# A change to a kernel

A Trainium2 kernel in raw Bass. Each change is traced through the code before it is run; then its result is given, and at the end why.

## The inputs

From the reference program:

~~~python
D_MODEL = 1024
BATCH = 1
SEQ = 512
DEPTH = 2
DEC_BATCH = 1
DEC_SEQ = 32
PAST_LEN = 512
CHUNK = 64
HEAD_DIM = 64
A_HEADS = 4
A_V = 2 * HEAD_DIM
A_WIDTH = A_HEADS * A_V
B_HEADS = 8
B_WIDTH = B_HEADS * HEAD_DIM
BAND_CHUNKS = 8
BAND_PAST = BAND_CHUNKS * CHUNK
BAND_KEYS = BAND_PAST + CHUNK
REL_CLIP = 128
T5_BUCKETS = 32
T5_MAX_DIST = 128
Q_BLOCK = 128
AB_IN = 3 * A_WIDTH + 3 * B_WIDTH
AB_OUT = A_WIDTH + B_WIDTH
AB_SPLITS = (A_WIDTH, 2 * A_WIDTH, 3 * A_WIDTH, 3 * A_WIDTH + B_WIDTH, 3 * A_WIDTH + 2 * B_WIDTH)
C_HEADS = 4
C_INNER = D_MODEL
C_HEAD_DIM = C_INNER // C_HEADS
C_CONV = 4
C_IN = 2 * C_INNER + 2 * C_HEADS
MLSTM_CHUNK = CHUNK
N_EXPERTS = 64
TOP_K = 8
D_EXPERT = 256
D_SHARED = 256
ROUTE_SCALE = 2.5
MOE_BLOCK = 64
N_AB = (DEPTH + 1) // 2
N_C = DEPTH // 2
EPS = 1e-6
kernel_name = 'hybrid_stream_diffattn_band_mlstm_moe_step'
~~~

The reference program's inputs, by name, type and shape:

~~~text
x_prompt: float32 [1, 512, 1024]
x_sample: float32 [1, 32, 1024]
c_prompt: float32 [1, 1024]
c_sample: float32 [1, 1024]
cache_a_k: float32 [1, 1, 512, 4, 2, 64]
cache_a_v: float32 [1, 1, 512, 4, 128]
cache_b_k: float32 [1, 1, 512, 8, 64]
cache_b_v: float32 [1, 1, 512, 8, 64]
state_c_mem: float32 [1, 1, 4, 256, 256]
state_c_norm: float32 [1, 1, 4, 256]
state_c_max: float32 [1, 1, 4]
state_c_conv: float32 [1, 1, 3, 1024]
norm_g: float32 [2, 2, 1024]
w_mod: float32 [2, 1024, 6144]
b_mod: float32 [2, 6144]
t5_bias: float32 [32, 4]
ab_w_in: float32 [1, 1024, 3072]
ab_qk_g: float32 [1, 4, 64]
ab_lambda: float32 [1, 4, 64]
ab_head_g: float32 [1, 128]
ab_rel_bias: float32 [1, 257, 8]
ab_w_out: float32 [1, 1024, 1024]
c_w_in: float32 [1, 1024, 2056]
c_b_if: float32 [1, 2, 4]
c_conv_w: float32 [1, 4, 1024]
c_conv_b: float32 [1, 1024]
c_w_qkv: float32 [1, 3, 4, 256, 256]
c_head_g: float32 [1, 1024]
c_skip: float32 [1, 1024]
c_w_out: float32 [1, 1024, 1024]
router_w: float32 [2, 1024, 64]
router_b: float32 [2, 64]
exp_w1: float32 [2, 64, 1024, 256]
exp_w3: float32 [2, 64, 1024, 256]
exp_w2: float32 [2, 64, 256, 1024]
sh_w1: float32 [2, 1024, 256]
sh_w3: float32 [2, 1024, 256]
sh_w2: float32 [2, 256, 1024]
~~~

## The kernel

This version passes the check below. Parts that the changes do not touch are left out, as marked.

~~~python
from contextlib import ExitStack
import concourse.bass as bass
import concourse.mybir as mybir
import numpy as np
F32, I32, U32 = mybir.dt.float32, mybir.dt.int32, mybir.dt.uint32
ALU = mybir.AluOpType
ACT = mybir.ActivationFunctionType
AX = mybir.AxisListType.X
P = 128
D = 1024
KT = D // P
TP, TS = 512, 32
T = TP + TS
PAST = 512
CH = 64
NE, DE = 64, 256
# ... lines 17 to 19 left out
TW = 640
# ... lines 21 to 24 left out
TH = T // 2
HALVES = [(0, TH, 0), (TH, TH, 512)]
PIECES = [(0, TH, 0, 0), (TH, TP - TH, 512, 0), (TP, TS, 512 + TP - TH, 1)]
def both(tile):
    return tile.rearrange("p (h c) -> p h c", h=2)[:, :, 0:TH]
def halves(row):
    return row.rearrange("p (h c) -> p h c", h=2)
# ... lines 32 to 42 left out
        self.nc, self.I, self.O = nc, ins, outs
        self.ctx = ExitStack()
        self.named, self.sems = 0, []
    def sem(self, name):
        self.named += 1
        self.sems.append(self.nc.alloc_semaphore(name=f"{name}_{self.named}"))
        return self.sems[-1]
# ... lines 50 to 53 left out
    def sb(self, name, shape, ctx=None, dtype=F32):
        self.named += 1
        return (ctx or self.ctx).enter_context(self.nc.sbuf_tensor(f"{name}_{self.named}", shape, dtype))
class Chain:
    def __init__(self, eng, sem):
        self.eng, self.sem, self.n = eng, sem, 0
    def __call__(self, ins):
# ... lines 61 to 67 stand in the diff
def fixed(g):
    nc = g.nc
    g.ps = g.ctx.enter_context(nc.psum_tensor("ps", [P, 4, 1024], F32))
    g.xT = g.sb("xT", [P, KT, T])
    g.hT = g.sb("hT", [P, KT, T])
    g.ident = g.sb("ident", [P, P])
    g.ones = g.sb("ones", [P, P])
    g.halves = g.sb("halves", [P, P])
# ... lines 76 to 81 stand in the diff
    dram = lambda n, s: nc.dram_tensor(n, s, F32, kind="Internal").ap()
    g.bias_rows = dram("bias_rows", [12, RELS])
    g.h_rows, g.y_pairs = dram("h_rows", [T, ROW]), dram("y_pairs", [8 * PAIR_ROWS, D])
def setup(g, early):
    nc, I = g.nc, g.I
# ... lines 87 to 89 left out
    with ExitStack() as c:
        xtok = g.sb("xtok", [P, 5, D], c)
        cT = g.sb("cT", [P, 2, KT], c)
        sc, bmod = g.sc, g.bmod
        slab = g.sb("slab", [P, EARLY, KT, D], c)
# ... lines 95 to 102 left out
        with nc.Block() as block:
# ... lines 104 to 117 left out
            def _(pool):
                step = Chain(pool, consts)
                step(pool.memset(sc[:], 0.0))
                step(pool.memset(g.ident[:], 0.0))
                step(pool.affine_select(out=g.ident[:], in_=g.ident[:], compare_op=ALU.not_equal, fill=1.0, base=0,
# ... lines 123 to 131 left out
                                        base=1 - P, pattern=[[1, P]], channel_multiplier=1))
                step(pool.memset(g.ones[:], 1.0))
                step(pool.memset(g.epsv[:], EPS))
# ... lines 135 to 140 stand in the diff
                act.wait_ge(small_in, 64)
                act.wait_ge(consts, 1)
                for gr in range(2):
                    act.activation(sc[:, :, gr], cT[:, gr, :], ACT.Silu).then_inc(c_ready, 1)
# ... lines 145 to 148 left out
            def _(pe):
                pe.wait_ge(consts, N_CONSTS)
# ... lines 151 to 176 left out
            def _(dve):
# ... lines 178 to 188 left out
                for i in range(EARLY):
                    dve.wait_ge(turn_done, i + 1)
                    mod_bias(g, dve, i, g.ps[:, 1, 512 * i:512 * i + 2 * KT]).then_inc(mod_out, 1)
# ... lines 192 to 200 stand in the diff
        last = pe.matmul(out[32 * q:32 * q + 32], g.sc[:, k, :], row[:, 256 * q:256 * q + 256],
                         start=(k == 0), stop=(k == KT - 1))
    return last
# ... lines 204 to 209 left out
def mod_bias(g, dve, i, turned):
    l, m = divmod(i, 6)
    return dve.tensor_tensor(g.modT[:, l, m], turned.rearrange("p (j c) -> p j c", c=2),
                             g.bmod[:, l, m, :].unsqueeze(2).to_broadcast([P, KT, 2]), ALU.add)
def scale_rows(g, dve, l, s):
    return dve.scalar_tensor_tensor(
        out=g.scaleA[:, l, s], in0=g.modT[:, l, 1 + 3 * s], scalar=1.0,
        in1=g.normg[:, l, s, :].unsqueeze(2).to_broadcast([P, KT, 2]), op0=ALU.add, op1=ALU.mult)
class Norm:
    def __init__(self, g, l, s, std, rstd):
# ... lines 220 to 227 stand in the diff
    act.wait_ge(nm.ss_done, 1)
def norm_squares_dve(g, dve, nm):
    for k in range(0, KT, 2):
        dve.tensor_tensor(g.hT[:, k + 1], g.xT[:, k + 1], g.xT[:, k + 1], ALU.mult).then_inc(nm.odd_done, 1)
        dve.wait_ge(nm.sq_done, k // 2 + 1)
        dve.wait_ge(nm.odd_done, k // 2 + 1)
        dve.tensor_tensor(g.hT[:, k], g.hT[:, k], g.hT[:, k + 1], ALU.add).then_inc(nm.pair_done, 1)
# ... lines 235 to 246 stand in the diff
            act.activation(g.hT[:, k, t0:t0 + n], g.hT[:, k, t0:t0 + n], ACT.Identity,
                           bias=g.modT[:, nm.l, 3 * nm.s, k, gr:gr + 1]).then_inc(nm.h_done, 1)
# ... lines 249 to 259 stand in the diff
    with ExitStack() as c:
        ring, ring_in = a.ring, a.ring_in
        ktok = g.sb("ktok", [P, 2, 512], c)
# ... lines 263 to 269 stand in the diff
        rows = g.sb("rows", [4, RELS], c)
        rrows = g.sb("rrows", [8, RELS], c)
        k_stored = [g.sem("k_stored0"), g.sem("k_stored1")]
        cache_in, v_in, v_stored, rows_out = (g.sem(x) for x in (
            "cache_in", "v_in", "v_stored", "rows_out"))
        prod, slab_used, sq_done, ss_done, std_done, qk_out, vec, gains = (g.sem(x) for x in (
            "prod", "slab_used", "sq_done", "ss_done", "std_done", "qk_out", "vec", "gains"))
# ... lines 277 to 287 left out
        def sums(pe, i):
            pe.wait_ge(sq_done, i + 1)
            if i >= 1:
                pe.wait_ge(std_done, i)
# ... lines 292 to 294 left out
        with nc.Block() as block:
            @block.sync
            def _(sp):
# ... lines 298 to 311 left out
                sp.dma_start(g.bias_rows[0:4, :], rows[:]).then_inc(rows_out, 16)
                sp.dma_start(g.bias_rows[4:12, :], rrows[:]).then_inc(rows_out, 16)
                sp.wait_ge(rows_out, 32)
# ... lines 315 to 320 stand in the diff
                        pe.wait_ge(ring_in[n % 2], 16 * (n // 2 + 1))
                    if i >= 2:
                        pe.wait_ge(raw_out, i - 1)
                        pe.wait_ge(sq_done, i - 1)
                    for k in range(KT):
                        if i == 0:
                            pe.wait_ge(nm.h_done, 2 * k + 2)
                        for t0, m, c0 in HALVES:
                            last = pe.matmul(g.ps[:, i % 2, c0:c0 + m], ring[:, n % 2, k, j * P:(j + 1) * P],
                                             g.hT[:, k, t0:t0 + m], start=(k == 0), stop=(k == KT - 1))
# ... lines 331 to 353 left out
                for i in range(10):
                    ab, tt = divmod(i, 5)
                    t0, m = TILES[tt]
                    if i < 2:
                        pe.wait_ge(std_done, 16)
# ... lines 359 to 376 left out
            def _(act):
                norm_act(g, act, nm)
                for i in range(17):
                    if i < 16:
# ... lines 381 to 383 left out
                        act.activation(halves(sq[:, i % 2]), both(g.ps[:, i % 2]), ACT.Square).then_inc(sq_done, 1)
                        if i >= 2:
                            act.wait_ge(qk_out, i - 1)
                        act.activation(halves(raw[:, i % 2]), both(g.ps[:, i % 2]), ACT.Copy).then_inc(raw_out, 1)
                    if i >= 1:
# ... lines 389 to 391 left out
                        act.activation(halves(std[:, (i - 1) % 2]), both(g.ps[:, 2]), ACT.Sqrt, bias=g.epsv[:],
                                       scale=1.0 / 64).then_inc(std_done, 1)
# ... lines 394 to 417 left out
            def _(dve):
# ... lines 419 to 424 left out
                dve.tensor_copy(rrows[:, 0:256], rel[:, 0:1].to_broadcast([8, 256])).then_inc(row_out, 1)
                dve.tensor_copy(rrows[:, 256:far], rel[:, 0:1].to_broadcast([8, far - 256])).then_inc(row_out, 1)
# ... lines 427 to 429 left out
                for i in range(16):
                    n, j = divmod(i, 4)
                    gain = (qkgs if n % 2 == 0 else qkg)[:, n:n + 1]
                    dve.wait_ge(std_done, i + 1)
# ... lines 434 to 461 left out
def attention(g, a):
    nc, I = g.nc, g.I
    UNITS = [(tt, h) for h in range(12) for tt in (0, 3)] + [(tt, h) for h in range(12) for tt in (1, 2, 4)]
# ... lines 465 to 470 left out
    with ExitStack() as c:
        bias = g.sb("bias", [P, 12, TW], c)
# ... lines 473 to 499 left out
        for i, (tt, h) in enumerate(UNITS):
            first.append(first[-1] + len(maps(h)))
            unit_of += [i] * len(maps(h))
        with nc.Block() as block:
# ... lines 504 to 520 left out
            def _(pool):
                pool.wait_ge(near_in, 16)
                pool.memset(bias[CH:P, :, TW - CH:TW], MASKED).then_inc(masked, 1)
# ... lines 524 to 588 left out
            def _(act):
                def exp(i):
# ... lines 591 to 594 left out
                    for m in range(len(maps(h))):
                        s = first[i] + m
                        act.wait_ge(max_done, s + 1)
                        act.activation(E[0:n, s % SLOTS, 0:w], E[0:n, s % SLOTS, 0:w], ACT.Exp,
                                       bias=neg[0:n, i % 4, m:m + 1], accum_out=rs[0:n, i % 4, m:m + 1]
# ... lines 600 to 624 left out
            def _(dve):
# ... lines 626 to 653 left out
                def finish(i):
                    tt, h = UNITS[i]
                    n, w = TILES[tt][1], width(tt)
                    nm = len(maps(h))
# ... lines 658 to 661 left out
                    if h >= 4:
                        dve.reciprocal(r, rs[0:n, i % 4, 0:nm]).then_inc(p_ready, 1)
# ... lines 664 to 699 left out
def ab_merge(g, a):
    nc, I = g.nc, g.I
    with ExitStack() as c:
        w = g.sb("w", [P, KT, D], c)
        sq = g.sb("sq", [P, 2, 512], c)
# ... lines 705 to 707 left out
        w_in, hg_in, vec, ss_done, std_done, norm_done, ot_done, oa_out, ob_out, hgs = (g.sem(x) for x in (
# ... lines 709 to 711 left out
        with nc.Block() as block:
# ... lines 713 to 717 left out
            def _(dve):
# ... lines 719 to 726 left out
                for tt, (t0, n) in enumerate(TILES):
                    dve.wait_ge(std_done, tt + 1)
# ... lines 729 to 738 left out
            def _(act):
                for tt, (t0, n) in enumerate(TILES):
                    act.wait_ge(ss_done, tt + 1)
                    act.activation(ss[0:n, tt, 4:8], ss[0:n, tt, 0:4], ACT.Sqrt, bias=g.epsv[0:n], scale=1.0 / P
                                   ).then_inc(std_done, 1)
                act.wait_ge(hgs, 1)
                for tt, (t0, n) in enumerate(TILES):
                    act.wait_ge(ot_done, 2 * tt + 1)
                    act.activation(a.oT[:, 0:4, t0:t0 + n], g.ps[:, 0, (tt % 2) * 512:(tt % 2) * 512 + 4 * n].rearrange(
                        "p (j t) -> p j t", j=4), ACT.Copy, scale=hg[:, 1:2]).then_inc(oa_out, 1)
# ... lines 749 to 767 left out
def out_product(g, pe, w, src, xsq, ready=None):
    for j in range(KT):
# ... lines 770 to 778 left out
        if j >= 1:
            pe.wait_ge(g.xsq_done, j)
            square_sum(g, pe, xsq[:, (j - 1) % 2], j - 1).then_inc(g.xsq_used, 1)
    pe.wait_ge(g.xsq_done, KT)
    square_sum(g, pe, xsq[:, (KT - 1) % 2], KT - 1).then_inc(g.xsq_used, 1)
# ... lines 784 to 792 left out
        for t0, n, c0, gr in PIECES:
# ... lines 794 to 802 left out
UNITS = [i for i in range(LAST) for _ in range(SIZES[i])]
NQ = len(UNITS) // 4
# ... lines 805 to 808 left out
NCOL = NQ + NOV + 1
SLOTS, EARLY_SLOTS = 5, 3
ROW = D + NE
NO_ROW = float(1 << 20)
PAIR_ROWS = 1024
assert len(UNITS) % 4 == 0 and NQ % 2 == 0
# ... lines 815 to 822 left out
    return rows
def dispatch(g, l):
    nc, I = g.nc, g.I
# ... lines 826 to 832 stand in the diff
        warm = g.sb("warm", [P, 1], c)
        code = g.sb("code", [P, 5, 8], c)
# ... lines 835 to 848 left out
        eidx, before = g.sb("eidx", [NE, 1], c), g.sb("before", [NE, NE], c)
        pairid = g.sb("pairid", [P, 5, 8], c)
        htok = g.sb("htok", [P, 2, D], c)
        sil, hid = g.sil, g.hid
        lg, lgt, lg_tok, sg, vec, consts, id_col, sched_in = (g.sem(x) for x in (
            "lg", "lgt", "lg_tok", "sg", "vec", "consts", "id_col", "sched_in"))
# ... lines 855 to 858 left out
        code_done, dt_done, own_done, ov_done, eq_done, pos_done, tab_mm, tab_done, rows_done = (g.sem(x) for x in (
            "code_done", "dt_done", "own_done", "ov_done", "eq_done", "pos_done", "tab_mm", "tab_done", "rows_done"))
        ht_done, ht_out, up1, up3, sil_done, hid_done, tables, ov_tables = (g.sem(x) for x in (
# ... lines 862 to 868 stand in the diff
            def _(sp):
                g.first_loads(sp)
                sp.dma_start(sched[:], I["schedule"].to_broadcast([NE, 3, NE])).then_inc(sched_in, 16)
                for tt, (t0, n) in enumerate(TILES):
                    sp.wait_ge(ht_out, 2 * tt + 2)
                    sp.dma_start(g.h_rows[t0:t0 + n, 0:D], htok[0:n, tt % 2]).then_inc(h_stored[tt % 2], 16)
# ... lines 875 to 880 left out
            def _(pool):
# ... lines 882 to 901 left out
                for tt, (t0, n) in enumerate(TILES):
                    pool.dma_start(g.h_rows[t0:t0 + n, D:ROW], z[0:n, tt]).then_inc(gate_stored, 16)
# ... lines 904 to 910 left out
            def _(pe):
                def turn_rows(i):
                    tt, half_row = divmod(i, 2)
                    t0, n = TILES[tt]
                    if i >= 2:
                        pe.wait_ge(ht_out, i - 1)
                    for j in range(4):
                        last = pe.transpose(flat(6 + i % 2)[0:n, j * P:(j + 1) * P],
                                            g.hT[:, half_row * 4 + j, t0:t0 + n], g.ident[:])
                    last.then_inc(ht_done, 1)
                def shared_up(m, w, tile, done, ks):
                    for k in ks:
                        for t0, n, c0 in HALVES:
                            last = pe.matmul(g.ps[:, tile, c0:c0 + n], w[:, k, m * P:(m + 1) * P],
# ... lines 925 to 930 stand in the diff
                    for t0, n, c0 in HALVES:
                        for odd in range(2):
                            last = pe.matmul(g.ps[odd * NE:(odd + 1) * NE, 1, c0:c0 + n], rw[:, k + odd, :],
                                             g.hT[:, k + odd, t0:t0 + n], start=(k == 0), stop=(k == KT - 2))
                    if k < KT - 2:
                        pe.wait_ge(g.w1_in, 16)
                        shared_up(0, w1, 2, up1, [k // 2])
                last.then_inc(lg, 1)
                for i in range(2):
                    turn_rows(i)
                pe.wait_ge(consts, 3)
                pe.wait_ge(lgt, 2)
# ... lines 943 to 979 stand in the diff
                    for j in range(8):
# ... lines 981 to 988 stand in the diff
                norm_act(g, act, nm)
                act.activation(warm[:], g.epsv[:], ACT.Sigmoid)
                act.wait_ge(lg, 1)
                act.activation(lgT[:, 0:TH], g.ps[:, 1, 0:TH], ACT.Copy).then_inc(lgt, 1)
                for i in range(10):
                    if i == 2:
                        act.wait_ge(lg_tok, 1)
                        act.activation(s[:, 0:4], flat(0)[:, 0:4 * NE].rearrange("p (t e) -> p t e", e=NE), ACT.Sigmoid
                                       ).then_inc(sg, 1)
                        act.activation(s[0:TS, 4], flat(0)[0:TS, 4 * NE:5 * NE], ACT.Sigmoid).then_inc(sg, 1)
# ... lines 999 to 1003 left out
                    act.activation(htok[0:n, tt % 2, half_row * 512:half_row * 512 + 512], flat(6 + i % 2)[0:n, :],
                                   ACT.Copy).then_inc(ht_out, 1)
                act.wait_ge(up1, 1)
                act.activation(halves(sil[:]), both(g.ps[:, 2]), ACT.Silu).then_inc(sil_done, 1)
                act.wait_ge(consts, N_IOTAS)
                for tt, (t0, n) in enumerate(TILES):
# ... lines 1010 to 1012 left out
                    for j in range(8):
                        act.activation(colhot[0:n, tt % 2, j], eq[0:n, tt % 2, j], ACT.Copy,
                                       scale=pairid[0:n, tt, j:j + 1]).then_inc(id_col, 1)
                act.wait_ge(up1, 2)
                act.wait_ge(hid_done, 1)
                act.activation(halves(sil[:]), both(g.ps[:, 1]), ACT.Silu).then_inc(sil_done, 1)
            @block.vector
            def _(dve):
# ... lines 1021 to 1026 left out
                dve.wait_ge(sg, 2)
# ... lines 1028 to 1045 left out
                dve.tensor_scalar(diag[:], g.ident[0:NE, 0:NE], key[:, 0:1], None, ALU.mult).then_inc(key_done, 1)
# ... lines 1047 to 1060 left out
                dve.tensor_copy(g.bexp[:, 0:NE], small[0:1, NE:2 * NE]).then_inc(tables, 1)
# ... lines 1062 to 1089 left out
                def hot_places(tt):
# ... lines 1091 to 1093 left out
                    dve.tensor_tensor(poshot[0:n, tt % 2], pos_row[0:n].unsqueeze(1).to_broadcast([n, 8, P]),
                                      posf[0:n, tt].unsqueeze(2).to_broadcast([n, 8, P]), ALU.is_equal
# ... lines 1096 to 1104 left out
                for n, ts, nt in GRID:
                    dve.scalar_tensor_tensor(out=z[0:n, ts], in0=z[0:n, ts], scalar=2.5,
                                             in1=tot[0:n, ts, 1:2].to_broadcast([n, nt, NE]), op0=ALU.mult, op1=ALU.mult
                                             ).then_inc(gate_done, 1)
                dve.wait_ge(ov_done, 1)
                dve.tensor_copy(g.bexp[:, NE:NE + NOV], small[0:1, 0:NOV]).then_inc(ov_tables, 1)
                dve.tensor_copy(g.rounds[:], firsts[0:1, 1:2]).then_inc(ov_tables, 1)
# ... lines 1112 to 1120 stand in the diff
                step(dve.tensor_scalar(pads[:], tab[:], 0.0, NO_ROW, ALU.is_equal, ALU.mult))
                step(dve.scalar_tensor_tensor(out=vals[:], in0=tab[:], scalar=-1.0, in1=pads[:], op0=ALU.add, op1=ALU.add))
# ... lines 1123 to 1131 stand in the diff
def expert_weights(g, l, name, e):
    return g.I[name][l, bass.ds(e, 1)].rearrange("a r n -> (a r) n")
def load_up(g, l, sp, slot, e, done=None):
# ... lines 1135 to 1143 left out
def experts(g, l):
    nc = g.nc
    with ExitStack() as c:
# ... lines 1147 to 1151 left out
        silu, hid, gate = g.sb("silu", [P, DE], c), g.sb("hidq", [P, DE], c), g.sb("gate", [P, 1], c)
# ... lines 1153 to 1155 left out
        turned, hgt, lifted, half_low, lowered, turned_hid, sil_done, hid_done, hidt, gate_set, y_act, y_dve, passed = (
            g.sem(x) for x in ("turned", "hgt", "lifted", "half_low", "lowered", "turned_hid", "sil_done", "hid_done",
# ... lines 1158 to 1165 left out
        def flat(b):
            return g.ps[:, b // 2, (b % 2) * 512:(b % 2) * 512 + 512]
# ... lines 1168 to 1174 left out
        with nc.Block() as block:
# ... lines 1176 to 1194 left out
            def _(pool):
# ... lines 1196 to 1202 left out
                def scatter(q):
                    pool.wait_ge(y_act, q + 1)
                    pool.wait_ge(y_dve, q + 1)
# ... lines 1206 to 1209 left out
                for q in range(NQ):
                    if q + 3 < NQ:
                        gather_next(q + 3)
                    if q + 3 == NQ:
                        pool.wait_ge(turned, NQ - 1)
                        pool.wait_ge(gate_set, NQ - 1)
# ... lines 1216 to 1222 left out
                pool.wait_ge(put[0], 16 * (NQ // 2))
                pool.wait_ge(put[1], 16 * (NQ // 2))
# ... lines 1225 to 1242 left out
            def _(pe):
                def turn_rows(b, done):
                    for k in range(KT):
                        last = pe.transpose(flat(TURN[k // 4])[:, (k % 4) * P:(k % 4 + 1) * P], hg[b][:, k * P:(k + 1) * P],
                                            g.ident[:])
                    last.then_inc(done, 1)
# ... lines 1249 to 1278 left out
                def lower(q):
# ... lines 1280 to 1283 left out
                    if q >= 1:
                        pe.wait_ge(y_act, q)
                        pe.wait_ge(y_dve, q)
                    lower_rows([i % SLOTS for i in QUADS[q]], (half_low, lowered))
                turn(0)
                for q in range(NQ):
                    lift(q)
                    if q + 1 < NQ:
                        turn(q + 1)
                    else:
                        pe.wait_ge(x_got, 16)
                        turn_rows(0, x_turned)
                    if q >= 1:
                        lower(q - 1)
                    pe.wait_ge(hid_done, q + 1)
# ... lines 1299 to 1306 stand in the diff
                    lift_rows([XS] * 4, x_lifted)
# ... lines 1308 to 1313 stand in the diff
            @block.scalar
            def _(act):
                def copy_turned(done):
                    for half in range(2):
                        act.activation(hgT[:, half * 4:half * 4 + 4, :], flat(TURN[half]).rearrange(
                            "p (k t) -> p k t", k=4), ACT.Copy).then_inc(done, 1)
                def result(q):
# ... lines 1321 to 1323 left out
                    act.activation(y[q % 2][:, 0:512], flat(Y[0]), ACT.Copy).then_inc(y_act, 1)
                act.wait_ge(turned, 1)
                copy_turned(hgt)
                for q in range(NQ):
                    act.wait_ge(lifted, q + 1)
                    act.activation(silu[:], flat(UP)[:, 0:DE], ACT.Silu).then_inc(sil_done, 1)
                    if q + 1 < NQ:
# ... lines 1331 to 1336 left out
                with act.Fori(0, m) as o:
# ... lines 1338 to 1343 left out
                    act.activation(silu[:], flat(UP)[:, 0:DE], ACT.Silu).then_inc(x_sil, 1)
                    act.wait_ge(x_half, o + 1)
                    act.wait_ge(x_room, o + 1)
                    act.activation(y[0][:, 0:512], flat(Y[0]), ACT.Copy).then_inc(x_act, 1)
            @block.vector
            def _(dve):
# ... lines 1350 to 1361 left out
                def result(q):
# ... lines 1363 to 1365 left out
                    dve.tensor_copy(y[q % 2][:, 512:1024], flat(Y[1])).then_inc(y_dve, 1)
                for q in range(NQ):
                    keep_gate(q)
                    dve.wait_ge(gate_set, q + 1)
                    dve.wait_ge(sil_done, q + 1)
                    product().then_inc(hid_done, 1)
                    dve.wait_ge(hid_done, q + 1)
# ... lines 1373 to 1375 left out
                    dve.tensor_copy(hidT[:], flat(HID)[:, 0:2 * P].rearrange("p (k t) -> p k t", k=2)).then_inc(hidt, 1)
                result(NQ - 1)
                m = more_blocks(dve)
                with dve.Fori(0, m) as o:
                    e = dve.value_load(g.bexp[0:1, bass.ds(o + NE, 1)], min_val=0, max_val=NE - 1)
                    dve.wait_ge(x_got, 16 * o + 16)
                    dve.tensor_copy(gate[:], hg[0][:, bass.ds(e + D, 1)]).then_inc(x_gate, 1)
                    dve.tensor_copy(fromL[:], g.from_row[:, bass.ds(o + NQ + 1, 1)]).then_inc(x_from, 1)
                    dve.wait_ge(x_room, o + 1)
                    dve.tensor_copy(toL[:], g.to_row[:, bass.ds(o + NQ, 1)]).then_inc(x_to, 1)
# ... lines 1386 to 1389 left out
                    dve.tensor_copy(hidT[:], flat(HID)[:, 0:2 * P].rearrange("p (k t) -> p k t", k=2)).then_inc(x_hidt, 1)
                    dve.wait_ge(x_lowered, o + 1)
                    dve.tensor_copy(y[0][:, 512:1024], flat(Y[1])).then_inc(x_dve, 1)
                    dve.sem_inc(x_free, 1)
def combine(g, l):
    nc = g.nc
    ORDER = [4, 0, 1, 2, 3]
    with ExitStack() as c:
# ... lines 1398 to 1402 left out
        with nc.Block() as block:
            @block.sync
            def _(sp):
                pair_rows = g.y_pairs.rearrange("(j t) d -> t j d", j=8)
                for q in range(4):
                    sp.dma_start(ys[q * TS:(q + 1) * TS], pair_rows[TP:T, :, q * 256:(q + 1) * 256]).then_inc(ys_in, 16)
# ... lines 1409 to 1443 left out
            def _(dve):
# ... lines 1445 to 1455 left out
                def routed(i):
                    tt = ORDER[i]
                    t0, n = TILES[tt]
                    gr = 1 if tt == 4 else 0
# ... lines 1460 to 1479 left out
def moe(g, l):
    with ExitStack() as c:
        g.bexp, g.rounds = g.sb("bexp", [1, NE + NOV], c, I32), g.sb("rounds", [1, 1], c, I32)
        g.from_row, g.to_row = (g.sb(x, [P, NCOL], c, U32) for x in ("from_row", "to_row"))
        g.w2s, g.hid = g.sb("w2s", [P, 2, D], c), g.sb("hid", [P, 2, T], c)
        with ExitStack() as cw:
# ... lines 1486 to 1490 left out
            with ExitStack() as c1:
                g.rw, g.rb = g.sb("rw", [P, KT, NE], c1), g.sb("rb", [P, NE], c1)
                g.w1s, g.w3s, g.sil = g.sb("w1s", [P, KT, DE], c1), g.sb("w3s", [P, KT, DE], c1), g.sb("sil", [P, T], c1)
                g.rw_in, g.rb_in, g.w1_in, g.w3_in, g.w2_in = (g.sem(x) for x in ("rw_in", "rb_in", "w1_in", "w3_in", "w2_in"))
                def first_loads(sp):
                    sp.dma_start(g.rw[:], g.I["router_w"][l].rearrange("(p k) e -> p k e", k=KT)).then_inc(g.rw_in, 16)
                    sp.dma_start(g.rb[:], g.I["router_b"][l:l + 1, :].to_broadcast([P, NE])).then_inc(g.rb_in, 16)
                    sp.dma_start(g.w1s[:], g.I["sh_w1"][l].rearrange("(p k) n -> p k n", k=KT)).then_inc(g.w1_in, 16)
                    sp.dma_start(g.w3s[:], g.I["sh_w3"][l].rearrange("(p k) n -> p k n", k=KT)).then_inc(g.w3_in, 16)
# ... lines 1500 to 1536 left out
XW = TP + TS + 6
CW = XW - 3
CONV = [(0, TP, 0), (TP + 3, TS, 1)]
class Layer1:
    pass
def c_project(g, a):
# ... lines 1543 to 1549 stand in the diff
        mx4, mxb = g.sb("mx4", [4, 1], c), g.sb("mxb", [P, 4], c)
        mx_in, abs_done, exp_done, ln_done, m_done, nm_done, em_done, max_stored = (g.sem(x) for x in (
            "mx_in", "abs_done", "exp_done", "ln_done", "m_done", "nm_done", "em_done", "max_stored"))
# ... lines 1553 to 1557 left out
        with nc.Block() as block:
            @block.sync
            def _(sp):
# ... lines 1561 to 1563 left out
                sp.dma_start(mxb[:], I["state_c_max"][0].to_broadcast([P, 4])).then_inc(mx_in, 16)
# ... lines 1565 to 1569 left out
                with nc.allow_non_contiguous_dma(reason="four maxima"):
                    sp.dma_start(O["max_prompt"][0].rearrange("a h -> h a"), m[:, TP - 1:TP]).then_inc(max_stored, 16)
                    sp.dma_start(O["max_sample"][0].rearrange("a h -> h a"), m[:, T - 1:T]).then_inc(max_stored, 16)
                sp.wait_ge(xc_out, 24)
                with nc.allow_non_contiguous_dma(reason="conv rows, turned"):
                    for name, c0 in (("conv_prompt", TP), ("conv_sample", XW - 3)):
# ... lines 1576 to 1580 left out
            @block.gpsimd
            def _(pool):
                pool.memset(a.xcT[:, :, 0:3], 0.0).then_inc(zero, 1)
# ... lines 1584 to 1589 stand in the diff
                        if gate == 0:
                            pe.wait_ge(nm.h_done, 2 * k + 2)
                        for t0, m, c0 in HALVES:
                            last = pe.matmul(g.ps[0:4, 2 + gate, c0:c0 + m], wg[:, k, 4 * gate:4 * gate + 4],
                                             g.hT[:, k, t0:t0 + m], start=(k == 0), stop=(k == KT - 1))
# ... lines 1595 to 1627 left out
            def _(act):
# ... lines 1629 to 1631 left out
                act.activation(af[:], af[:], ACT.Exp, scale=-1.0).then_inc(exp_done, 1)
                act.wait_ge(exp_done, 1)
                act.activation(af[:], af[:], ACT.Ln, bias=g.ones[0:4, 0:1]).then_inc(ln_done, 1)
                for i in range(16):
# ... lines 1636 to 1641 left out
                    else:
                        act.activation(halves(a.og[:, i - 8]), both(g.ps[:, i % 2]), ACT.Sigmoid).then_inc(o_out, 1)
                    if i == 2:
                        act.wait_ge(m_done, 1)
                        act.activation(em[:], m[:], ACT.Exp, scale=-1.0).then_inc(em_done, 1)
                    if 4 <= i < 8:
                        act.wait_ge(bc_done, 2 * (i - 4) + 2)
                        act.activation(halves(a.EB[:, i - 4]), both(g.ps[:, 3]), ACT.Copy).then_inc(eb_out, 1)
                    if i == 7:
# ... lines 1651 to 1653 left out
                        for h in range(4):
                            act.activation(a.ws[:, 0:4, h], a.uT[:, 0:4, h], ACT.Exp, bias=a.NB[:, h, TP - 1:TP]
                                           ).then_inc(w_done, 1)
                            act.activation(a.ws[0:TS, 4, h:h + 1], a.uT[0:TS, 4, h:h + 1], ACT.Exp,
                                           bias=a.NB[0:TS, h, T - 1:T]).then_inc(w_done, 1)
# ... lines 1659 to 1669 left out
            def _(dve):
# ... lines 1671 to 1698 left out
                for h in range(4):
                    dve.wait_ge(bc_done, 2 * h + 1)
                    dve.tensor_copy(halves(a.NB[:, h]), both(g.ps[:, 2])).then_inc(nb_out, 1)
# ... lines 1702 to 1718 left out
    nc, I = g.nc, g.I
# ... lines 1720 to 1776 left out
def c_attend(g, a):
    nc, I = g.nc, g.I
    with ExitStack() as c:
# ... lines 1780 to 1794 left out
        def flat(b):
            return g.ps[:, b // 2, (b % 2) * 512:(b % 2) * 512 + 512]
# ... lines 1797 to 1801 left out
        with nc.Block() as block:
# ... lines 1803 to 1854 left out
            def _(act):
                def weights(h):
# ... lines 1857 to 1859 left out
                    for j in range(4):
                        act.activation(W[:, OFF[j]:OFF[j] + P], diag[:, j], ACT.Exp, bias=a.uT[:, j, h:h + 1]
                                       ).then_inc(w_done, 1)
                        if j < 3:
                            act.activation(W[:, OFF[j] + P:OFF[j] + LEN[j]], a.NB[:, h, (j + 1) * P:TP], ACT.Exp,
                                           bias=a.uT[:, j, h:h + 1]).then_inc(w_done, 1)
                    act.activation(WS[:], diag[0:TS, 4, 0:TS], ACT.Exp, bias=a.uT[0:TS, 4, h:h + 1]).then_inc(w_done, 1)
                weights(0)
                for h in range(4):
# ... lines 1869 to 1873 left out
                    act.activation(den[:, 0:TP], flat(PROMPT[2]), ACT.Abs).then_inc(den_out, 1)
                    act.activation(den[:, TP:T], sample_part(2), ACT.Abs).then_inc(den_out, 1)
            @block.vector
            def _(dve):
# ... lines 1878 to 1899 left out
                def finish(h):
# ... lines 1901 to 1903 left out
                    for e in range(2):
                        hc = a.hcT[:, 2 * h + e, 0:T]
                        dve.tensor_tensor(hc[:, 0:TP], flat(PROMPT[e]), rd[:, 0:TP], ALU.mult).then_inc(num_out, 1)
                        dve.tensor_tensor(hc[:, TP:T], sample_part(e), rd[:, TP:T], ALU.mult).then_inc(num_out, 1)
# ... lines 1908 to 1916 left out
                dve.tensor_copy(nb[:], a.nrm[:].unsqueeze(2).to_broadcast([P, 8, P])).then_inc(nb_done, 1)
# ... lines 1918 to 1925 left out
def c_finish(g, a):
    nc, I, O = g.nc, g.I, g.O
    with ExitStack() as c:
# ... lines 1929 to 1931 left out
        std, rstd = a.EB[0:4, 0, :], a.EB[0:4, 1, :]
        nrmo = g.sb("nrmo", [P, 2, 8], c)
        sq = a.og
# ... lines 1935 to 1939 left out
        w_in, p_in, selector, sq_done, ss_done, std_done, rstd_done, spread, gain_done, mix_done = (
            g.sem(x) for x in ("w_in", "p_in", "selector", "sq_done", "ss_done", "std_done", "rstd_done", "spread",
# ... lines 1942 to 1944 left out
        with nc.Block() as block:
# ... lines 1946 to 1971 left out
            def _(act):
# ... lines 1973 to 1976 left out
                act.activation(halves(std), both(g.ps[0:4, 0]), ACT.Sqrt, bias=g.epsv[0:4], scale=1.0 / 256
                               ).then_inc(std_done, 1)
                squares(g, act, sq)
            @block.tensor
            def _(pe):
# ... lines 1982 to 1989 left out
                for h in range(4):
                    pe.wait_ge(kw_done, 5 * (h + 1))
                    if h == 0:
                        pe.wait_ge(std_done, 1)
# ... lines 1994 to 2012 left out
                pe.wait_ge(rstd_done, 1)
                for h in range(4):
# ... lines 2015 to 2019 left out
                    last.then_inc(spread, 1)
# ... lines 2021 to 2023 left out
            def _(dve):
# ... lines 2025 to 2032 left out
                dve.wait_ge(std_done, 1)
                dve.reciprocal(rstd, std).then_inc(rstd_done, 1)
                for h in range(4):
# ... lines 2036 to 2039 left out
                    for gr in range(2):
                        for d in range(2):
                            dve.wait_ge(prod, 4 * h + 2 * gr + d + 1)
# ... lines 2043 to 2184 left out
~~~

## The check

Each version is built for the chip and then run in the instruction-level simulator with its race detector on. The run must end, and the outputs must be finite and agree with the reference within bounds. A version can fail by a data race, a semaphore race, a deadlock, NaN or inf, wrong values, a read of memory that it has not written, or a refusal by the build. The simulator fills memory that was never written with NaN and refuses most reads of bytes that still belong to an earlier tile.

## Change 1, to the kernel above

~~~diff
--- before.py
+++ after.py
@@ -61,7 +61,8 @@
         self.n += 1
         ins.then_inc(self.sem, 1)
         self.eng.wait_ge(self.sem, self.n)
-N_CONSTS = 14
+N_CONSTS = 19
+TQ = T // 4
 NSLAB = 12
 EARLY = 2
 CHUNKS = KT // 2
@@ -76,6 +77,7 @@
     g.headsel = g.sb("headsel", [4, 4, P])
     g.flip = g.sb("flip", [P, P])
     g.epsv = g.sb("epsv", [P, 1])
+    g.first_of = g.sb("first_of", [P, P])
     g.modT = g.sb("modT", [P, 2, 6, KT, 2])
     g.scaleA = g.sb("scaleA", [P, 2, 2, KT, 2])
     g.normg = g.sb("normg", [P, 2, 2, KT])
@@ -135,6 +137,9 @@
                 step(pool.memset(g.halves[:], 0.0))
                 step(pool.memset(g.halves[0:64, 0:64], 1.0))
                 step(pool.memset(g.halves[64:128, 64:128], 1.0))
+                step(pool.memset(g.first_of[:], 0.0))
+                for q in range(4):
+                    step(pool.memset(g.first_of[32 * q:32 * q + 1, :], 1.0))
                 assert step.n == N_CONSTS
             @block.scalar
             def _(act):
@@ -192,9 +197,10 @@
                 dve.wait_ge(mod_out, EARLY)
                 scale_rows(g, dve, 0, 0).then_inc(vec, 1)
                 dve.wait_ge(vec, 1)
-def square_sum(g, pe, sq, k):
-    for t0, n, c0 in HALVES:
-        last = pe.matmul(g.ps[:, 0, c0:c0 + n], g.ones[:], sq[:, t0:t0 + n], start=(k == 0), stop=(k == KT - 1))
+def square_sum(g, pe, sq, k, last_k=KT - 1):
+    for q in range(4):
+        last = pe.matmul(g.ps[32 * q:32 * q + 32, 0, 0:TQ], g.ones[:, 0:32], sq[:, TQ * q:TQ * q + TQ],
+                         start=(k == 0), stop=(k == last_k))
     return last
 def mod_product(g, pe, out, row, k):
     for q in range(4):
@@ -220,8 +226,8 @@
         self.l, self.s, self.std, self.rstd = l, s, std, rstd
         self.sq_done, self.odd_done, self.pair_done, self.ss_done = (g.sem(x) for x in (
             "sq_done", "odd_done", "pair_done", "ss_done"))
-        self.std_done, self.rstd_done, self.h_half, self.h_done = (g.sem(x) for x in (
-            "std_done", "rstd_done", "h_half", "h_done"))
+        self.std_done, self.rstd_done, self.spread, self.h_half, self.h_done = (g.sem(x) for x in (
+            "std_done", "rstd_done", "spread", "h_half", "h_done"))
 def norm_squares_act(g, act, nm):
     for k in range(0, KT, 2):
         act.activation(g.hT[:, k], g.xT[:, k], ACT.Square).then_inc(nm.sq_done, 1)
@@ -235,12 +241,18 @@
 def norm_squares_pe(g, pe, nm):
     for k in range(0, KT, 2):
         pe.wait_ge(nm.pair_done, k // 2 + 1)
-        for t0, n, c0 in HALVES:
-            last = pe.matmul(g.ps[:, 0, c0:c0 + n], g.ones[:], g.hT[:, k, t0:t0 + n],
-                             start=(k == 0), stop=(k == KT - 2))
+        last = square_sum(g, pe, g.hT[:, k], k, KT - 2)
     last.then_inc(nm.ss_done, 1)
+def norm_pe(g, pe, nm):
+    pe.wait_ge(nm.rstd_done, 1)
+    for q in range(4):
+        for t0, t1 in ((TQ * q, min(TQ * q + TQ, TP)), (TP, T)):
+            if t0 >= TQ * q and t1 <= TQ * q + TQ:
+                last = pe.matmul(g.ps[:, 3, t0:t1], g.first_of[32 * q:32 * q + 32, :],
+                                 nm.rstd[32 * q:32 * q + 32, t0 - TQ * q:t1 - TQ * q], start=True, stop=True)
+    last.then_inc(nm.spread, 1)
 def norm_act(g, act, nm):
-    act.activation(halves(nm.std), both(g.ps[:, 0]), ACT.Sqrt, bias=g.epsv[:], scale=1.0 / D).then_inc(nm.std_done, 1)
+    act.activation(nm.std, g.ps[:, 0, 0:TQ], ACT.Sqrt, bias=g.epsv[:], scale=1.0 / D).then_inc(nm.std_done, 1)
     for k in range(KT):
         act.wait_ge(nm.h_half, 2 * (k + 1))
         for t0, n, gr in GROUPS:
@@ -249,11 +261,11 @@
 def norm_dve(g, dve, nm):
     dve.wait_ge(nm.std_done, 1)
     dve.reciprocal(nm.rstd, nm.std).then_inc(nm.rstd_done, 1)
-    dve.wait_ge(nm.rstd_done, 1)
+    dve.wait_ge(nm.spread, 1)
     for k in range(KT):
         for t0, n, gr in GROUPS:
             dve.scalar_tensor_tensor(out=g.hT[:, k, t0:t0 + n], in0=g.xT[:, k, t0:t0 + n],
-                                     scalar=g.scaleA[:, nm.l, nm.s, k, gr:gr + 1], in1=nm.rstd[:, t0:t0 + n],
+                                     scalar=g.scaleA[:, nm.l, nm.s, k, gr:gr + 1], in1=g.ps[:, 3, t0:t0 + n],
                                      op0=ALU.mult, op1=ALU.mult).then_inc(nm.h_half, 1)
 def ab_project(g, a):
     nc, I, O = g.nc, g.I, g.O
@@ -263,7 +275,7 @@
         cktok = g.sb("cktok", [P, 4, 2, 512], c)
         raw, sq = g.sb("raw", [P, 2, T], c), g.sb("sq", [P, 2, T], c)
         std, rstd = g.sb("std", [P, 2, T], c), g.sb("rstd", [P, 2, T], c)
-        nm = Norm(g, 0, 0, std[:, 0], rstd[:, 0])
+        nm = Norm(g, 0, 0, std[:, 0, 0:TQ], rstd[:, 0, 0:TQ])
         raw_out, q_part = g.sem("raw_out"), g.sem("q_part")
         qkg, qkgs = a.qkg, g.sb("qkgs", [P, 4], c)
         oh, t5, rel, small_in = a.oh, a.t5, a.rel, a.small_in
@@ -315,6 +327,7 @@
                 sp.wait_ge(v_in, 32)
             @block.tensor
             def _(pe):
+                norm_pe(g, pe, nm)
                 for i in range(16):
                     n, j = divmod(i, 4)
                     if j == 0:
@@ -826,7 +839,7 @@
     with ExitStack() as c:
         rw, rb, w1, w3, w2 = g.rw, g.rb, g.w1s, g.w3s, g.w2s
         w_in, rb_in = g.rw_in, g.rb_in
-        nm = Norm(g, l, 1, g.sb("std", [P, T], c)[:], g.sb("rstd", [P, T], c)[:])
+        nm = Norm(g, l, 1, g.sb("std", [P, TQ], c)[:], g.sb("rstd", [P, TQ], c)[:])
         s, sel, z = g.sb("s", [P, 5, NE], c), g.sb("sel", [P, 5, NE], c), g.sb("z", [P, 5, NE], c)
         biased, lgT, fold = g.sb("biased", [P, 5, NE], c), g.sb("lgT", [P, T], c), g.sb("fold64", [P, NE], c)
         m8, tot = g.sb("m8", [P, 5, 8], c), g.sb("tot", [P, 5, 2], c)
@@ -862,7 +875,7 @@
             "ht_done", "ht_out", "up1", "up3", "sil_done", "hid_done", "tables", "ov_tables"))
         def flat(b):
             return g.ps[:, b // 2, (b % 2) * 512:(b % 2) * 512 + 512]
-        small = flat(6)
+        small = flat(1)
         N_IOTAS = 14
         with nc.Block() as block:
             @block.sync
@@ -925,6 +938,7 @@
                                              g.hT[:, k, t0:t0 + n], start=(k == 0), stop=(k == KT - 1))
                     if ks[-1] == KT - 1:
                         last.then_inc(done, 1)
+                norm_pe(g, pe, nm)
                 pe.wait_ge(w_in, 16)
                 for k in range(0, KT, 2):
                     pe.wait_ge(nm.h_done, 2 * k + 4)
@@ -943,37 +957,40 @@
                 for tt, (t0, n) in enumerate(TILES):
                     last = pe.matmul(flat(0)[0:n, tt * NE:(tt + 1) * NE], lgT[:, t0:t0 + n], fold[:], start=True, stop=True)
                 last.then_inc(lg_tok, 1)
-                for i in range(2, 10):
+                for i in range(2, 4):
                     turn_rows(i)
-                shared_up(0, w1, 2, up1, [3, 4, 5, 6, 7])
-                pe.wait_ge(sg, 2)
+                shared_up(0, w1, 2, up1, [3])
+                for i in range(4, 6):
+                    turn_rows(i)
+                shared_up(0, w1, 2, up1, [4])
                 pe.wait_ge(sel_done, 2)
                 for tt, (t0, n) in enumerate(TILES):
                     last = pe.transpose(g.ps[0:NE, 1, t0:t0 + n], sel[0:n, tt, :], g.ident[0:n, 0:n])
                 last.then_inc(mt_done, 1)
-                pe.wait_ge(g.w3_in, 16)
-                shared_up(0, w3, 0, up3, [0, 1])
+                shared_up(0, w1, 2, up1, [5, 6])
                 pe.wait_ge(key_done, 1)
                 pe.wait_ge(consts, N_IOTAS)
-                pe.wait_ge(ht_out, 10)
                 pe.matmul(small[0:NE, 0:NE], g.ones[0:NE, 0:NE], diag[:], start=True, stop=True).then_inc(kr_done, 1)
-                shared_up(0, w3, 0, up3, [2])
+                shared_up(0, w1, 2, up1, [7])
                 pe.wait_ge(place_done, 1)
                 pe.matmul(small[0:1, NE:2 * NE], eidx[:], place[:], start=True, stop=True).then_inc(be_done, 1)
-                shared_up(0, w3, 0, up3, [3])
+                for i in range(6, 8):
+                    turn_rows(i)
                 pe.wait_ge(blocks_done, 1)
                 pe.matmul(small[0:NE, 2 * NE:2 * NE + 1], before[:], blocks[:], start=True, stop=True)
                 pe.matmul(small[0:NE, 2 * NE + 1:2 * NE + 2], g.ones[0:NE, 0:NE], blocks[:], start=True, stop=True
                           ).then_inc(st_done, 1)
-                shared_up(0, w3, 0, up3, [4, 5])
+                for i in range(8, 10):
+                    turn_rows(i)
                 pe.wait_ge(code_done, 1)
+                pe.wait_ge(ht_out, 10)
                 for tt, (t0, n) in enumerate(TILES):
                     last = pe.transpose(flat(7)[0:n, tt * NE:(tt + 1) * NE], cum[:, t0:t0 + n], g.ident[0:NE, 0:NE])
                 last.then_inc(dt_done, 1)
-                shared_up(0, w3, 0, up3, [6, 7])
+                shared_up(1, w1, 1, up1, [0, 1, 2, 3, 4])
                 pe.wait_ge(own_done, 1)
                 pe.matmul(small[0:1, 0:NOV], eidx[:], owns[:], start=True, stop=True).then_inc(ov_done, 1)
-                shared_up(1, w1, 1, up1, range(KT))
+                pe.wait_ge(sil_done, 1)
                 for tt, (t0, n) in enumerate(TILES):
                     pe.wait_ge(pos_done, tt + 1)
                     pe.wait_ge(id_col, 8 * tt + 8)
@@ -981,8 +998,13 @@
                         last = pe.matmul(flat(5)[:, 0:NCOL], poshot[0:n, tt % 2, j, :], colhot[0:n, tt % 2, j, :],
                                          start=(tt == 0 and j == 0), stop=(tt == 4 and j == 7))
                     last.then_inc(tab_mm, 1)
-                pe.wait_ge(hid_done, 1)
-                shared_up(1, w3, 0, up3, range(KT))
+                    if tt < 3:
+                        shared_up(1, w1, 1, up1, [5 + tt])
+                pe.wait_ge(ov_tables, 2)
+                pe.wait_ge(g.w3_in, 16)
+                shared_up(0, w3, 0, up3, range(KT))
+                pe.wait_ge(tab_done, 1)
+                shared_up(1, w3, 2, up3, range(KT))
                 pe.wait_ge(g.w2_in, 16)
             @block.scalar
             def _(act):
@@ -1112,9 +1134,6 @@
                 for tt in range(2, 5):
                     hot_columns(tt)
                     hot_places(tt)
-                dve.wait_ge(sil_done, 1)
-                dve.wait_ge(up3, 1)
-                dve.tensor_tensor(halves(hid[:, 0]), both(g.ps[:, 0]), halves(sil[:]), ALU.mult).then_inc(hid_done, 1)
                 dve.wait_ge(tab_mm, 5)
                 dve.tensor_copy(tab[:], flat(5)[:, 0:NCOL]).then_inc(tab_done, 1)
                 dve.wait_ge(tab_done, 1)
@@ -1123,9 +1142,12 @@
                 dve.tensor_copy(g.to_row[:], vals[:]).then_inc(rows_done, 1)
                 dve.wait_ge(rows_done, 1)
                 dve.tensor_scalar(g.from_row[:], g.to_row[:], PAIR_ROWS - 1, None, ALU.bitwise_and).then_inc(rows_done, 1)
+                dve.wait_ge(sil_done, 1)
+                dve.wait_ge(up3, 1)
+                dve.tensor_tensor(halves(hid[:, 0]), both(g.ps[:, 0]), halves(sil[:]), ALU.mult).then_inc(hid_done, 1)
                 dve.wait_ge(sil_done, 2)
                 dve.wait_ge(up3, 2)
-                dve.tensor_tensor(halves(hid[:, 1]), both(g.ps[:, 0]), halves(sil[:]), ALU.mult).then_inc(hid_done, 1)
+                dve.tensor_tensor(halves(hid[:, 1]), both(g.ps[:, 2]), halves(sil[:]), ALU.mult).then_inc(hid_done, 1)
                 dve.wait_ge(hid_done, 2)
                 dve.wait_ge(rows_done, 2)
                 dve.wait_ge(ov_tables, 2)
@@ -1299,8 +1321,6 @@
                     turn_hidden(turned_hid)
                 lower(NQ - 1)
                 m = more_blocks(pe)
-                pe.wait_ge(y_act, NQ)
-                pe.wait_ge(y_dve, NQ)
                 with pe.Fori(0, m) as o:
                     pe.wait_ge(x_in, 48 * o + 48)
                     pe.wait_ge(x_hgt, o + 1)
@@ -1308,6 +1328,8 @@
                     pe.wait_ge(x_hid, o + 1)
                     turn_hidden(x_turned_hid)
                     pe.wait_ge(x_hidt, o + 1)
+                    pe.wait_ge(y_act, NQ)
+                    pe.wait_ge(y_dve, NQ)
                     lower_rows([XS] * 4, (x_half, x_lowered))
                     pe.wait_ge(x_got, 16 * o + 32)
                     turn_rows(0, x_turned)
@@ -1543,7 +1565,7 @@
     nc, I, O = g.nc, g.I, g.O
     with ExitStack() as c:
         ring, wg, cw, cb = a.ring, a.wg, a.cw, a.cb
-        nm = Norm(g, 1, 0, g.sb("std", [P, T], c)[:], g.sb("rstd", [P, T], c)[:])
+        nm = Norm(g, 1, 0, g.sb("std", [P, TQ], c)[:], g.sb("rstd", [P, TQ], c)[:])
         ring_in, wg_in, cw_in, prev_in = a.ring_in, a.wg_in, a.cw_in, a.prev_in
         af, lf, zr, b, u, M, m, nM, em = (g.sb(x, [4, T], c) for x in (
             "af", "lf", "zr", "b", "u", "M", "m", "nM", "em"))
@@ -1584,6 +1606,7 @@
             @block.tensor
             def _(pe):
                 norm_squares_pe(g, pe, nm)
+                norm_pe(g, pe, nm)
                 pe.wait_ge(wg_in, 32)
                 for gate in range(2):
                     for k in range(KT):
~~~

### Trace

1. Hunks in order.
- N_CONSTS 14 to 19; TQ = 544 // 4 = 136.
- New SBUF tile `g.first_of` [128,128], 512 B per partition; five Pool memsets through `consts`.
- `square_sum`: four column tiles into `ps[32q:32q+32, 0, 0:136]`, bank 0 only.
- Norm gains `spread`; `norm_squares_pe` calls `square_sum`; new `norm_pe` writes tile 3 (banks 6, 7).
- `norm_act` reads [128,136]; `norm_dve` takes in1 from PSUM tile 3.
- Norm buffers shrink in dispatch and c_project; ab_project slices its std/rstd.
- `norm_pe` is called on the PE in three blocks.
- dispatch: `small` goes from flat(6) to flat(1) (bank 1); the PE order is rewritten; waits on `sg`, `hid_done` go; waits on `sil_done`, `ov_tables`, `tab_done` come; the second w3 product moves to tile 2; the first `hid` product on DVE comes after the tables.
- experts: the `y_act`/`y_dve` waits move inside Fori.

2. Constants. Fourteen steps plus one zero memset plus four rows gives 19, which meets `assert step.n == N_CONSTS`. The rows start at partitions 0, 32, 64, 96. Chain waits after each memset, so the 1.0 rows follow the 0.0 fill. The setup PE waits on all 19 and later blocks follow it. Earlier counts keep their meaning, because the new steps are last.

3. `square_sum`. For q=0 the columns are 0:136, for q=3 408:544. Output [32,136], stationary `g.ones[:, 0:32]`, K=128. Each q is its own quadrant of bank 0. Does start at q=1 clear the sum of q=0? The Trainium skill's PSUM page puts the zero region at the bank times the quadrants written, so each quadrant keeps its bits. It also allows different column tiles in one bank. In `norm_squares_pe`, k is 0,2,4,6 with last_k = 6, so stop falls on 6. The other calls use 0 to 7. All 32 rows of a quadrant carry the same finite sum; nothing of `ps[:, 0, 0:TQ]` is unwritten when Sqrt reads it.

4. `norm_pe` by hand. q=0: (0,136) passes, (512,544) fails t1 <= 136. q=1: (136,272). q=2: (272,408). q=3: (408,512), with rstd columns 0:104, then (512,544), with columns 104:136. Every token is covered once and no matmul crosses column 512. Each contraction is 32 rows with only row 32q of `first_of` equal to 1, so the result is rstd of that token on 128 partitions. Both operands start at 32q, a legal row position. Repeated start clears bits, not data, and nothing accumulates.

5. Can those matmuls collide? The row tiles differ (0, 32, 64, 96) and q=0 to 3 all write bank 6 on all quadrants. The PSUM page warns that different row tiles may not access one bank at the same time, and that the ISA does not restrict it. They are on one engine, in program order, with no semaphore between them. Their columns are disjoint, so an address-based detector finds no overlap. Whether the simulator models row-tile concurrency is not shown; this stays open as a hardware hazard.

6. Norm handoff. ACT increments `std_done`, DVE writes rstd and increments `rstd_done`, PE waits on it and increments `spread` on the last matmul. Matmuls complete in order, so that covers all five. DVE waits on `spread` before reading tile 3. The `scalar_tensor_tensor` has one PSUM tensor input; xT and the scalar are in SBUF. Groups 0:512 and 512:544 stay in banks 6 and 7. The removed `rstd_done` wait on DVE is covered, since DVE no longer reads rstd.

7. Who overwrites tile 3 next? ab_project: the i == 0 loop waits `h_done` up to 16, which follows all 16 `h_half`. dispatch: the router loop's last wait is 2*6+4 = 16, before `turn_rows(0)` into flat(6). c_project: gate 0 waits to 16 before gate 1 writes tile 3. In ab_project, later writes of rstd[:,0] by DVE follow `spread`. In c_project the squares in hT are read by PE before `ss_done`, which precedes DVE's overwrite. All ordered.

8. dispatch, bank 1 for `small`. flat(0) logits sit in bank 0. The `sg` wait is gone, but DVE has `dve.wait_ge(sg, 2)` before sel, and PE waits `sel_done`, so the Sigmoid reads are over by then. The `small` matmuls are still gated by key, place, blocks and own. Tile 0 is fully overwritten by w3 only after `pe.wait_ge(ov_tables, 2)`, which follows the last copy from `small`. Since `small` left bank 6, `ht_out` 10 is needed only for flat(7), and it stands before the cum transposes.

9. Coverage of w1, m=0: [0],[1],[2] in the router loop, then [3],[4],[5,6],[7]; `up1` reaches 1 at [7]. m=1: [0..4], then [5],[6],[7] for tt=0,1,2, giving `up1` 2. turn_rows: 0,1, then 2-3, 4-5, 6-7, 8-9. All complete.

10. Is tile 1 free when m=1 starts, now before `own_done`? It held the sel transposes, read by DVE to form cum. PE has passed `code_done`, which hands over the finished cum. Whether DVE reads tile 1 again between `code_done` and `own_done` stands in left-out lines; printed lines show no such read.

11. flat(5) is half of tile 2, which Silu reads. `pe.wait_ge(sil_done, 1)` orders the first tab matmul after it. The second w3 product into tile 2 waits `tab_done` 1, after DVE's copy. The tab group in bank 5 stays open while m=1 accumulates in banks 2 and 3; the banks differ, so no bits are cleared.

12. Deadlock hunt. ACT: ten ht copies need turns 0 to 9, all issued before PE waits `ht_out` 10. Silu needs `up1` 1, issued earlier. id_col needs eq from DVE and tab_mm from PE, both advancing. DVE waits `tab_mm` 5, then makes tab_done, then waits `up3` 1. PE needs only ov_tables and w3_in for that, then tab_done. ACT's second Silu waits `up1` 2 and `hid_done` 1; DVE gives the latter after `up3` 1 without needing ACT's second. No cycle. sil is overwritten only after `hid_done` 1, and tile 0 is no longer reused by the second product, so PE's dropped `hid_done` wait loses nothing.

13. experts. In trip 0, lift writes UP, whose readers ended by `hid_done` NQ; turn_hidden writes HID, whose reader ended by hidt, awaited in the last `lower` (lines partly left out). Y is rewritten only in `lower_rows`, after the moved waits. Repeated trips meet them at once.

14. Space: 512 B are added everywhere; dispatch and c_project give back 2*(2176-544) = 3264 B. ab_project, attention and experts only grow; their totals cannot be formed.

15. Weighing. No certain fault was found. The riskiest new access is DVE's read of tile 3 as in1, closed by `dve.wait_ge(nm.spread, 1)` before and by the `h_done` waits to 16 after. The residual risks are the row tiles sharing bank 6, the early write of tile 1, and 512 B of space. The forecast is a pass, with a race as the next likeliest outcome.

Verdict before the run: it passes the check (chance of passing: 80 in 100).

### Result

The version failed with a data race.

~~~text
PsumBankConflict: PSUM bank conflict (core 0): PE WRITE(ps) and the earlier PE WRITE(ps) both use PSUM bank 6, partitions 0-31, and nothing orders them: the earlier instruction is PE instruction #201 and engine PE is only synchronized with PE instructions through #200. PSUM collision: two Tensor Engine matmuls from different row tiles (stationary operands at SBUF partitions 0 and 32, tiling mode 32x128) write the same PSUM bank quadrant (partitions 0-127 and 0-127) without ordering. The PE array runs different row tiles of one tiling mode concurrently; on trn2 this is NRT error 1004 (PSUM_COLLISION) at 4 or more fp32 columns per matmul and silently wrong sums at 1-2 columns.
Prior Instruction I-433 :  PE Matmult wait:S[rstd_done_61]>=1 out=[dt.float32@ps_set+3072:[[4096, 128], [1, 136]]] in=[dt.float32@rstd_55_set:[[1088, 32], [1, 136]], dt.float32@first_of_9_set:[[128, 32], [1, 128]]] start_tensor_calc=True stop_tensor_calc=True tile_size=(32, 128) tile_position=(0, 0) 
Current Instruction I-434 :  PE Matmult out=[dt.float32@ps_set+3208:[[4096, 128], [1, 136]]] in=[dt.float32@rstd_55_set+34816:[[1088, 32], [1, 136]], dt.float32@first_of_9_set+4096:[[128, 32], [1, 128]]] start_tensor_calc=True stop_tensor_calc=True tile_size=(32, 128) tile_position=(32, 0) 
~~~

## Trying a fix

Step 5 found this. I-433 reads SBUF partition 0 and I-434 partition 32, both writing bank 6 in `norm_pe`; nothing orders PE instruction #201 before I-434. A repair must make each row tile wait for the previous matmul's completion; `Chain` on `nm.spread` does that for all three callers.

~~~diff
--- before.py
+++ after.py
@@ -246,10 +246,10 @@
 def norm_pe(g, pe, nm):
     pe.wait_ge(nm.rstd_done, 1)
+    step = Chain(pe, nm.spread)
     for q in range(4):
         for t0, t1 in ((TQ * q, min(TQ * q + TQ, TP)), (TP, T)):
             if t0 >= TQ * q and t1 <= TQ * q + TQ:
-                last = pe.matmul(g.ps[:, 3, t0:t1], g.first_of[32 * q:32 * q + 32, :],
-                                 nm.rstd[32 * q:32 * q + 32, t0 - TQ * q:t1 - TQ * q], start=True, stop=True)
-    last.then_inc(nm.spread, 1)
+                step(pe.matmul(g.ps[:, 3, t0:t1], g.first_of[32 * q:32 * q + 32, :],
+                               nm.rstd[32 * q:32 * q + 32, t0 - TQ * q:t1 - TQ * q], start=True, stop=True))
 def norm_act(g, act, nm):
     act.activation(nm.std, g.ps[:, 0, 0:TQ], ACT.Sqrt, bias=g.epsv[:], scale=1.0 / D).then_inc(nm.std_done, 1)
@@ -262,5 +262,5 @@
     dve.wait_ge(nm.std_done, 1)
     dve.reciprocal(nm.rstd, nm.std).then_inc(nm.rstd_done, 1)
-    dve.wait_ge(nm.spread, 1)
+    dve.wait_ge(nm.spread, 5)
     for k in range(KT):
         for t0, n, gr in GROUPS:
~~~

Five matmuls now raise `spread` to 5, and PE waits for each count before the next, so no two row tiles overlap in bank 6. DVE waits for 5, so it reads tile 3 only when every token is written. The new count matches the five pieces, and no space is added. The remaining risk is a fault that the early stop hid, most likely in the reordered dispatch block, whose lines are partly left out. Chance of passing: 80 in 100.

The patched version passed the check.

The run confirms that the waits through `nm.spread` clear the message; the patched version was not run on a chip. The patch cures the fault. "A repair must make each row tile wait" is too strong: contracting all 128 rows, with a selector for each q that is 1 in row 32q alone, would also serve. Two waits exceed the need: before the piece 512:544, same row tile but bank 7, and after it.

## Why change 1 failed

The Trainium skill's PSUM page gives the rule: software must order different row tiles of one tiling mode that write one bank and quadrant, even at disjoint columns. Before the change `norm_dve` read `nm.rstd` from SBUF, and the sums contracted all 128 rows, so the norm had no such row tiles. The hazard is real on a chip: the page measured error 1004 at 4 or more fp32 columns per matmul; those in bank 6 write 104 or 136.

The trace in hindsight. Step 5 named the pair and the rule, then said "an address-based detector finds no overlap" and left the case open as a hardware hazard. Disjoint columns are no defence, since the PSUM page's rule is to guard by bank × quadrant. The printed slices `32 * q:32 * q + 32` of both operands, beside `g.ps[:, 3, t0:t1]`, were enough to settle it.

Step 6's order, that matmuls complete in program order, is sound for `spread` but does not separate row tiles. Step 15 ranked this certain, unguarded pattern beside the early write of tile 1 and the 512 B of space, for which nothing printed showed a fault; the patched version passes with both unchanged. Its "No certain fault was found" was false, and the riskiest new access was not DVE's read of tile 3, which is ordered, but PE's own writes to it.

Step 3 was right to pass `square_sum`: there K is 128 and only the column tile changes, which the page allows.

To carry over. When a change slices both matmul operands to fewer than 128 rows at differing start partitions, check that matmuls from different row tiles of one tiling mode never write the same PSUM bank and quadrant without a wait or an explicit drain between them, even at disjoint columns.
